# A change to a kernel

A Trainium2 kernel in raw Bass. Each change is traced through the code before it is run; then its result is given, and at the end why.

## The inputs

From the reference program:

~~~python
D_MODEL = 1024
BATCH = 1
SEQ = 512
DEPTH = 2
DEC_BATCH = 1
DEC_SEQ = 64
PAST_LEN = 1024
CHUNK = 64
HEAD_DIM = 64
A_HEADS = 4
A_WIDTH = A_HEADS * HEAD_DIM
A_BAND_CHUNKS = 8
A_WINDOW = A_BAND_CHUNKS * CHUNK
REL_MAX = 128
REL_SIZE = REL_MAX + CHUNK
B_HEADS = 8
B_WIDTH = B_HEADS * HEAD_DIM
Q_BLOCK = 128
C_GROUPS = 4
C_GROUP_W = 64
C_WIDTH = C_GROUPS * C_GROUP_W
C_CHUNK = 128
N_BRANCH = 3
P_TOTAL = 3 * A_WIDTH + 3 * B_WIDTH + B_HEADS + 2 * C_WIDTH + N_BRANCH * D_MODEL
D_FF = 2752
FFN_RES = 0.5
N_MOD = 9
RMS_EPS = 1e-6
NEG_INF = -1e30
FORGET_BIAS_INIT = 3.0
kernel_name = "hybrid_streaming_encoder_step"
_drawn_inputs = setup_inputs
def setup_inputs(seed: int = 0) -> dict:
    key = jax.random.key(seed)
    ks = jax.random.split(key, 26)
    def nrm(k, shape, s=1.0):
        return jax.random.normal(k, shape, jnp.float32) * s
    a_rows = min(A_WINDOW, PAST_LEN)
    return {
        "x_prompt": nrm(ks[0], (BATCH, SEQ, D_MODEL)),
        "x_sample": nrm(ks[1], (DEC_BATCH, DEC_SEQ, D_MODEL)),
        "c_prompt": nrm(ks[2], (BATCH, D_MODEL)),
        "c_sample": nrm(ks[3], (DEC_BATCH, D_MODEL)),
        "cache_a_k": nrm(ks[4], (DEPTH, DEC_BATCH, a_rows, A_HEADS, HEAD_DIM)),
        "cache_a_v": nrm(ks[5], (DEPTH, DEC_BATCH, a_rows, A_HEADS, HEAD_DIM)),
        "cache_b_k": nrm(ks[6], (DEPTH, DEC_BATCH, PAST_LEN, B_HEADS, HEAD_DIM)),
        "cache_b_v": nrm(ks[7], (DEPTH, DEC_BATCH, PAST_LEN, B_HEADS, HEAD_DIM)),
        "cache_b_logf": jax.nn.log_sigmoid(FORGET_BIAS_INIT + nrm(ks[8], (DEPTH, DEC_BATCH, PAST_LEN, B_HEADS))),
        "w_ada": nrm(ks[9], (DEPTH, D_MODEL, N_MOD * D_MODEL), 0.5 * D_MODEL ** -0.5),
        "b_ada": nrm(ks[10], (DEPTH, N_MOD * D_MODEL), 0.02),
        "norm_g": 1.0 + nrm(ks[11], (DEPTH, 6, D_MODEL), 0.01),
        "ffn_w1": nrm(ks[12], (DEPTH, 2, D_MODEL, 2 * D_FF), D_MODEL ** -0.5),
        "ffn_w2": nrm(ks[13], (DEPTH, 2, D_FF, D_MODEL), D_FF ** -0.5),
        "w_in": nrm(ks[14], (DEPTH, D_MODEL, P_TOTAL), D_MODEL ** -0.5),
        "b_forget": FORGET_BIAS_INIT + nrm(ks[15], (DEPTH, B_HEADS), 0.1),
        "b_gate": nrm(ks[16], (DEPTH, N_BRANCH * D_MODEL), 0.02),
        "a_rel_bias": nrm(ks[17], (DEPTH, A_HEADS, REL_SIZE), 0.5),
        "c_vnorm_g": 1.0 + nrm(ks[18], (DEPTH, C_WIDTH), 0.01),
        "c_spatial_w": nrm(ks[19], (DEPTH, C_GROUPS, C_CHUNK, C_CHUNK), C_CHUNK ** -0.5),
        "c_spatial_b": 1.0 + nrm(ks[20], (DEPTH, C_GROUPS, C_CHUNK), 0.1),
        "w_br_a": nrm(ks[21], (DEPTH, A_WIDTH, D_MODEL), A_WIDTH ** -0.5),
        "w_br_b": nrm(ks[22], (DEPTH, B_WIDTH, D_MODEL), B_WIDTH ** -0.5),
        "w_br_c": nrm(ks[23], (DEPTH, C_WIDTH, D_MODEL), C_WIDTH ** -0.5),
        "w_out": nrm(ks[24], (DEPTH, D_MODEL, D_MODEL), D_MODEL ** -0.5),
    }
def setup_inputs(seed=0):
    import zlib
    import numpy as np
    out = dict(_drawn_inputs(seed))
    spreads = {}
    factors = {'cache_b_logf': 46.388,
     'norm_g': 5.156,
     'b_gate': 8.0,
     'a_rel_bias': 3.011,
     'c_vnorm_g': 22.884,
     'cache_b_v': 3.444,
     'b_forget': 4.128}
    for name, (base, spread) in spreads.items():
        noise = np.random.default_rng([zlib.crc32(name.encode()), seed]).standard_normal(out[name].shape)
        drawn = base * np.exp(spread * noise) if base else spread * noise
        out[name] = jnp.asarray(drawn.astype(out[name].dtype))
    for name, factor in factors.items():
        out[name] = (out[name] * factor).astype(out[name].dtype)
    return out
~~~

## The kernel

This version passes the check below. Parts that the changes do not touch are left out, as marked.

~~~python
import numpy as np
import concourse.bass as bass
from concourse import mybir
F32 = mybir.dt.float32
F32R = mybir.dt.float32r
ACT = mybir.ActivationFunctionType
ALU = mybir.AluOpType
AXX = mybir.AxisListType.X
P = 128
D_MODEL = 1024
SEQ = 512
DEC = 64
# ... lines 13 to 41 left out
NCONST, NMASK = 2, 3
IDENT, ONES = range(NCONST)
# ... lines 44 to 63 left out
ADA_COLS = 256
# ... lines 65 to 76 left out
def ada_slot(l, ab, s):
    a, b = ADA_PART[l, ab]
    return range(min(b, a + 2 * s), min(b, a + 2 * s + 2))
# ... lines 80 to 180 left out
def build_program(nc, ins, outs):
# ... lines 182 to 203 left out
    w_at = arena[0]
    w_lo = sb("w_lo", [P, SLOTS, CHUNK_COLS], F32R)
    w_in = sb("w_raw", [P, SLOTS, CHUNK_COLS], at=w_at)
    ada_at = arena[0]
    ada_w = sb("ada_w", [P, 2, 4 * ADA_COLS])
    mask = sb("mask", [P, NMASK, P], at=ada_at)
    c_bias = sb("c_bias", [P, 2, P], at=ada_at + NMASK * P * 4)
    fx = sb("fx", [P, 6, NT, B_HEADS], at=ada_at + (NMASK + 2) * P * 4)
    ada_sum = sb("ada_sum", [P, ADA_COLS])
    const = sb("const", [P, NCONST, P])
    cond_s = sb("cond_silu", [P, 2 * KD + 30])
    eps_t = sb("eps", [P, 1])
    ada_all = sb("ada_all", [P, DEPTH * N_ADA, 2])
    norm_g = sb("norm_g", [P, DEPTH, 6, KD])
    pre_scale = sb("pre_scale", [P, 3, KD, 2])
    post_gate = sb("post_gate", [P, 3, KD, 2])
    r2 = sb("r2", [P, TOK])
    c_col = sb("c_col", [P, 8, 2])
    c_stat = sb("c_stat", [P, 3, NT])
    row = sb("row", [P, 3, PROBS])
    big = (arena[0] + ALIGN - 1) // ALIGN * ALIGN
    hid_hi = sb("hid_hi", [P, KF, TOK], F32R, at=big)
    hid_lo = sb("hid_lo", [P, KF - 1, TOK], F32R, at=big + KF * TOK * 4)
    sil = sb("sil", [P, KF, TOK], at=big)
    hid = sb("hid", [P, KF - 1, TOK], at=big + KF * TOK * 4)
    rms = sb("rms", [P, 3, TOK], at=big + 2 * TOK * 4)
    sq_h = sb("sq_h", [P, KD, TOK], at=big + 5 * TOK * 4)
    sq_in = sb("sq_in", [P, KD, XW], at=xl_at)
    start_bands = sb("start_bands", [P, TOK], at=big + 5 * TOK * 4)
    first_at = big + 7 * TOK * 4
    ada_first = sb("ada_first", [P, 2 * KD, 4 * ADA_COLS], at=first_at)
    cond = sb("cond", [P, KD, 2], at=first_at + 2 * KD * 4 * ADA_COLS * 4)
    o_hi = sb("o_hi", [P, KD, TOK], F32R, at=big)
    o_lo = sb("o_lo", [P, KD, TOK], F32R, at=big + KD * TOK * 4 + GAP)
    att = big + 2 * KD * TOK * 4 + GAP
    m_hi = sb("m_hi", [P, KD, TOK], F32R, at=att)
    m_lo = sb("m_lo", [P, KD, TOK], F32R, at=att + KD * TOK * 4 + GAP // 2)
    mx = att + 2 * KD * TOK * 4 + GAP // 2
    sig = sb("sig", [P, 3, TOK], at=mx)
    msum = sb("msum", [P, TOK], at=mx + 3 * TOK * 4)
    mtmp = sb("mtmp", [P, TOK], at=mx + 4 * TOK * 4)
    SC = PAST + DEC
    at = [att]
    def sa(name, shape, keep=True):
        t = sb(name, shape, at=at[0])
        if keep:
            at[0] += int(np.prod(shape[1:])) * 4
        return t
    f_rows = sa("f_rows", [B_HEADS, SEQ + SC], keep=False)
    prob = sa("prob", [P, PROBS, SC])
    prob_t = sa("prob_t", [P, 2, TOK])
    samples_t = prob_t[:, :, :].rearrange("p a n -> p (a n)")
    sp_at = at[0]
    decay_s = sa("decay_s", [P, SC])
    at[0] += SC * 4
    decay_p = sa("decay_p", [P, 2, SEQ])
    strip = sb("strip", [P, 2, STRIP], at=sp_at)
    v_tok_c = sb("v_tok_c", [P, NT, 256], at=sp_at)
    w_mix = sb("w_mix", [P, C_GROUPS, P], at=sp_at + NT * 1024)
    c_gain = sb("c_gain", [P, 256], at=sp_at + NT * 1024 + 2048)
    cache_k = sa("cache_k", [P, PAST])
    cache_v = sa("cache_v", [P, 8, P])
    q_st = sa("q_stage", [P, TOK])
    k_st = sa("k_stage", [P, TOK])
    v_st = sa("v_stage", [P, TOK])
    nxt = sa("next", [P, 3, TOK])
    v_tok = sa("v_tok", [P, NT, P])
    cache_f = sa("cache_f", [P, 8, B_HEADS])
    later_f = sa("later_f", [P, 8, B_HEADS])
    earlier_f = sa("earlier_f", [P, 4, B_HEADS])
    c_mix = sa("c_mix", [P, 2, TOK])
    logf = sa("logf", [P, NT, B_HEADS])
    b_forget = sa("b_forget", [P, B_HEADS])
    own_decay = sa("own_decay", [P, 2, P])
    b_gate = sa("b_gate", [P, 3, KD])
    assert at[0] <= nc.sbuf_usable_end
    ps = nc.alloc_psum_tensor("ps", [P, 8, 512], F32)
    pair = [ps[:, 2 * p:2 * p + 2, 0:HALF] for p in range(4)]
    sum_y = [ps[:, bank, 0:HALF] for bank in (4, 7)]
    def shifted(p):
# ... lines 284 to 289 stand in the diff
    score = [ps[:, 4, :], ps[:, 5, :]]
    turned = ps[:, 6, :]
    att_out = ps[:, 7, 0:P]
    turned_more = ps[0:DEC, 7, 256:256 + P]
    v_more = ps[0:DEC, 7, 384:384 + P]
    scratch = nc.dram_tensor("f_scratch", (DEPTH, B_HEADS, SEQ + SC), F32, kind="Internal").ap()
    def two(ap):
        return ap.rearrange("p (b n) -> p b n", b=2)
    S = lambda *a, **k: Signal(nc, *a, **k)
    raw_full = [S(f"raw_full{s}", 0, step=16) for s in range(SLOTS)]
    hi_ready = S("hi_ready", 0)
    lo_ready = S("lo_ready", 0)
    chunk_done = S("chunk_done", 0)
    acc_free = [S(f"acc_free{s}", GROUP_N[s], 1) for s in (0, 1)]
    first_full = [S(f"first_full{s}", 0, step=16) for s in range(4)]
    first_used = S("first_used", 0)
    ada_full = [S(f"ada_full{s}", 0, step=16) for s in (0, 1)]
    ada_used = S("ada_used", 0)
    ada_copied = S("ada_copied", 0)
    ada_turned = S("ada_turned", 0)
    ada_added = S("ada_added", 0)
    f2_done = S("f2_done", 0)
    alt_taken = S("alt_taken", 2)
    prod_hi = S("prod_hi", 2 * KF + KD)
    prod_lo = S("prod_lo", 2 * KF + KD)
    hid_ready = S("hid_ready", 2 * KF)
    merged = S("merged", KD)
    start_sq = S("start_sq", 0)
    start_summed = S("start_summed", 0)
    start_taken = S("start_taken", 0)
    start_stat = S("start_stat", 0)
    start_est = S("start_est", 0)
    start_folded = S("start_folded", 0)
    start_shift = S("start_shift", 0)
    post_ready = S("post_ready", 3)
    shift_high = S("shift_high", 3, 1)
    y_half = S("y_half", N_HALVES)
    sq_ready = S("sq_ready", N_PIECES)
    z_half = S("z_half", 3)
    y_added = S("y_added", N_PIECES, 2)
    sum_y_ready = S("sum_y_ready", 6)
    est_ready = S("est_ready", 6)
    h_ready = S("h_ready", 6 * len(H_GROUPS))
    x_high = S("x_high", 6 * KD)
    x_ready = S("x_ready", 6 * KD)
    sq_h_ready = S("sq_h_ready", 6 * KD)
    bands_ready = S("bands_ready", 3)
    bands_taken = S("bands_taken", 3)
    sum_h_ready = S("sum_h_ready", 3)
    est_h_ready = S("est_h_ready", 3)
    norm_made = S("norm_made", 3)
    raw_taken = S("raw_taken", 1)
    sil_ready = S("sil_ready", 2 * KF)
    g_scaled = S("g_scaled", 4)
    tail_made = S("tail_made", 2)
    tail_in = S("tail_in", 2, step=32)
    q_scaled = S("q_scaled", NP)
    v_scaled = S("v_scaled", NP)
    sig_ready = S("sig_ready", 3 * KD)
    cond_in = S("cond_in", 0, step=16)
    h_in = S("h_in", 0, step=16)
    start_in = S("start_in", 0, step=16)
    small_in = S("small_in", 0, step=16)
    roll_out = S("roll_out", 2, step=16)
    mix_in = S("mix_in", 7, step=16)
    cond_ready = S("cond_ready", 1)
    eps_ready = S("eps_ready", 1)
    nxt_full = S("nxt_full", 3)
    logits_turned = S("logits_turned", 1)
    f_neg = S("f_neg", 1)
    f_exp = S("f_exp", 1)
    f_sums_in = S("f_sums_in", 1)
    f_sums = S("f_sums", 1)
    f_rows_ready = S("f_rows_ready", 1)
    vc_turned = S("vc_turned", 1)
    vc_copied = S("vc_copied", 1)
    vc_ready = S("vc_ready", 1)
    mixed = S("mixed", 1)
    mix_ready = S("mix_ready", 1)
    strip_in = S("strip_in", A_PAIRS, step=16)
# ... lines 370 to 411 left out
    def _(sp):
        sp.dma_start(cond[:, :, :], ins["cond"]).then_inc(cond_in.sem, 16)
        sp.dma_start(h[:, :, :], ins["x"]).then_inc(h_in.sem, 16)
        for name, dst in (("const", const[:, :, :]), ("b_ada", ada_all[:, :, :])):
# ... lines 416 to 479 left out
    def _(pe):
        credits(pe, [prob_turned, o_summed])
        mm, turn_in = nc.tensor.matmul, nc.tensor.transpose
        def split_tile(out, c, t, hi, lo, cols, first, last, halves=BOTH):
            s = c % SLOTS
            wh, wl = w_hi[:, s, t * P:(t + 1) * P], w_lo[:, s, t * P:(t + 1) * P]
            for n, (w, xx) in enumerate(((wh, hi), (wh, lo), (wl, hi))):
                for b in halves[::-1] if cols is moving and n == 1 else halves:
                    width = cols(b).stop - cols(b).start
                    r = mm(ps[:, 2 * out + b, 0:width], w, xx[:, cols(b)],
                           start=first and n == 0, stop=last and n == 2)
            return r
        def tail_tile(out, c, t, halves):
            s, k = c % SLOTS, KF - 1
            for w in (w_hi, w_lo):
                for b in halves:
                    r = mm(ps[:, 2 * out + b, 0:HALF], w[:, s, t * P:(t + 1) * P], hid_hi[:, k, columns(b)],
# ... lines 497 to 513 left out
        def sum_of_y(l, j, b):
            pe.wait_ge(y_added.sem, y_added.done(l, last_piece(j, b)))
            mm(sum_y[b], const[:, ONES, :], acc_y[:, columns(b)], start=True, stop=True).then_inc(sum_y_ready.sem, 1)
        def bands_of_h(l, j, b, k0):
            pe.wait_ge(sq_h_ready.sem, sq_h_ready.done(l, x_index(j, b, k0 + BANDS - 1)))
            for n in range(BANDS):
                r = mm(pair[3][n * BAND:(n + 1) * BAND, b, :], const[:, ONES, 0:BAND], sq_h[:, k0 + n, columns(b)],
                       start=k0 == 0, stop=k0 > 0)
            if b and k0:
                r.then_inc(bands_ready.sem, 1)
        def sum_of_h(l, j):
            pe.wait_ge(bands_taken.sem, bands_taken.done(l, j))
            for b in BOTH:
                r = mm(pair[3][:, b, :], const[:, ONES, :], sq_h[:, 0, columns(b)], start=True, stop=True)
            r.then_inc(sum_h_ready.sem, 1)
        def first_group(l, ph, n):
            j = (l, n - 1) if n else (l - 1, 2)
            first = (l, n) == (0, 0)
            def some(b, group, ks):
                for k in ks:
                    pe.wait_ge(x_ready.sem, x_ready.done(l, x_index(n, b, k)))
                    for s in group:
                        r = x_half(l, ph, s, k, b)
                        if b and k == KD - 1:
                            r.then_inc(chunk_done.sem, 1)
            for s in (0, 1):
                chunk_ready(chunk(l, ph, s))
            some(0, (0, 1), (0, 1))
            chunk_ready(chunk(l, ph, 2))
            some(0, (2,), (0, 1))
            some(0, (0, 1, 2), (2,))
            if not first:
                sum_of_y(*j, 1)
            some(0, (0, 1, 2), (3, 4, 5))
            if not first:
                bands_of_h(*j, 0, 0)
            some(0, (0, 1, 2), (6, 7))
            if first:
                first_ada(FIRST_MODS[1])
                pe.wait_ge(start_shift.sem, start_shift.done(0, 0))
            for s in (0, 1):
                pair_free(l, ph, s, 0)
            for k in range(KD):
                some(1, (0, 1, 2), (k,))
                if not first and k in LATE_SUMS:
                    bands_of_h(*j, *LATE_SUMS[k])
        def start_squares():
            for k0 in (0, BANDS):
                pe.wait_ge(start_sq.sem, start_sq.done(0, k0 + BANDS - 1))
                for b in BOTH:
                    for n in range(BANDS):
                        r = mm(start_ps[n * BAND:(n + 1) * BAND, b, :], const[:, ONES, 0:BAND],
                               sq_in[:, k0 + n, columns(b)], start=k0 == 0, stop=k0 > 0)
            r.then_inc(start_summed.sem, 1)
        def start_sum():
            pe.wait_ge(start_taken.sem, start_taken.done(0, 0))
            for b in BOTH:
                r = mm(start_ps[:, b, :], const[:, ONES, :], start_bands[:, columns(b)], start=True, stop=True)
            r.then_inc(start_stat.sem, 1)
        def ada_slice(n, w, out):
            k = n % KD
            for j in range(4):
                r = mm(out[32 * j:32 * j + 32, :], cond_s[:, 2 * k:2 * k + 32], w[:, j * ADA_COLS:(j + 1) * ADA_COLS],
                       start=k == 0, stop=k == KD - 1)
            return r
        def first_ada(m):
            for n in range(m * KD, m * KD + KD):
                if n == FIRST_MODS[0] * KD + KD // 2:
                    start_sum()
                if n % (KD // 2) == 0:
                    half = first_full[n // (KD // 2)]
                    pe.wait_ge(half.sem, half.done(0, 0))
                r = ada_slice(n, ada_first[:, n, :], first_ps)
            r.then_inc(first_used.sem, 1)
            ada_turn_in(FIRST_MODS.index(m), first_turn[m])
        def ada_piece(n):
            m, k = divmod(n, KD)
            pe.wait_ge(ada_full[n % 2].sem, ada_full[n % 2].done(0, (n - RING_FROM) // 2))
            if k == 0:
                pe.wait_ge(ada_copied.sem, ada_copied.done(0, m - 1))
            ada_slice(n, ada_w[:, n % 2, :], ada_ps).then_inc(ada_used.sem, 1)
        def ada_turn_in(n, out):
            pe.wait_ge(ada_copied.sem, ada_copied.done(0, n))
            for q in (0, 1):
                r = turn_in(out[:, q * P:(q + 1) * P], ada_sum[:, q * P:(q + 1) * P], const[:, IDENT, :])
            r.then_inc(ada_turned.sem, 1)
        def ada_work(l, ab, s):
            if s and ada_slot(l, ab, s - 1) and ada_slot(l, ab, s - 1)[-1] % KD == KD - 1:
# ... lines 602 to 607 stand in the diff
            whole_chunk(l, ph, 3, 1, 1, x_hi, x_lo, moving,
                        gate=(lambda t: t == BANDS_AT and sum_of_h(*((l, n - 1) if n else (l - 1, 2))))
                        if l or n else None)
            for i in range(2, KF):
                whole_chunk(l, ph, 2 * i, 0, i - 1, x_hi, x_lo, moving)
                if i < KF - 1:
                    whole_chunk(l, ph, 2 * i + 1, 1, i, x_hi, x_lo, moving)
# ... lines 615 to 620 stand in the diff
                pair_free(l, ph, o % 2, o // 2)
                for t in f2_tiles(o):
                    c, k = chunk(l, ph, t // CHUNK_TILES), t - o * KF
                    if t % CHUNK_TILES == 0 or k == 0:
                        chunk_ready(c)
                    if o == 0:
                        pe.wait_ge(prod_lo.sem, prod_lo.done(l, at + k))
                    if k < KF - 1:
                        r = split_tile(o % 2, c, t % CHUNK_TILES, hid_hi[:, k, :], hid_lo[:, k, :], columns,
                                       k == 0, False)
                    else:
                        r = tail_tile(o % 2, c, t % CHUNK_TILES, BOTH)
                    if t % CHUNK_TILES == CHUNK_TILES - 1:
                        r.then_inc(chunk_done.sem, 1)
# ... lines 635 to 640 stand in the diff
                for t in f2_tiles(o):
                    c, k = chunk(l, ph, t // CHUNK_TILES), t - o * KF
                    if b == 0 and (t % CHUNK_TILES == 0 or k == 0):
                        chunk_ready(c)
                    if b and k == 4:
                        sum_of_y(l, n, 0)
                    if k < KF - 1:
                        r = split_tile(o % 2, c, t % CHUNK_TILES, hid_hi[:, k, :], hid_lo[:, k, :], columns,
                                       k == 0, False, (b,))
                    else:
                        r = tail_tile(o % 2, c, t % CHUNK_TILES, (b,))
                    if b == 0 and k == KF - 1:
                        r.then_inc(y_half.sem, 1)
                    if b and t % CHUNK_TILES == CHUNK_TILES - 1:
                        r.then_inc(chunk_done.sem, 1)
            if is_last(l, n):
                sum_of_y(l, n, 1)
        def out_products(l):
            for i in range(KD - 3):
                whole_chunk(l, "out", i, *y_pair(1, i), m_hi, m_lo, columns,
                            gate=(lambda t: pe.wait_ge(prod_lo.sem, prod_lo.done(l, KF + t))) if i == 0 else None)
            for b in BOTH:
                for i in OUT_HALVED:
                    c, (p, group) = chunk(l, "out", i), y_pair(1, i)
                    if b == 0:
                        chunk_ready(c)
                        if p < 2:
                            pair_free(l, "out", p, group)
                    for k in range(KD):
                        if b and i == KD - 3 and k == 5:
                            sum_of_y(l, 1, 0)
                        r = split_tile(p, c, k, m_hi[:, k, :], m_lo[:, k, :], columns, k == 0, k == KD - 1, (b,))
                    r.then_inc(chunk_done.sem if b else y_half.sem, 1)
        def project(l, T, j0, j1):
            for j in range(j0, j1):
                project_tile(l, T, j)
        def project_ahead(l, j):
            if j < (NP - 1) * TRI:
                project_tile(l, 2 + j // TRI, j % TRI)
            elif j < (NP - 1) * TRI + 2 * KD:
                project_more(l, "uc", j - (NP - 1) * TRI)
            else:
                project_more(l, "gate", j - (NP - 1) * TRI - 2 * KD)
        def project_tile(l, T, j):
            g, k = j // KD, j % KD
            c, p = chunk(l, "tri", 3 * T + g), g % 2
            if k == 0:
                chunk_ready(c)
                pair_free(l, "tri", p, T if p else 2 * T - 1 + g // 2)
            r = split_tile(p, c, k, x_hi[:, k, :], x_lo[:, k, :], moving, k == 0, k == KD - 1)
            if k == KD - 1:
                r.then_inc(chunk_done.sem, 1)
        def project_more(l, ph, j):
            s, k = j // KD, j % KD
            c = chunk(l, ph, s)
            if k == 0:
                chunk_ready(c)
                pair_free(l, ph, s, 0)
            r = split_tile(s, c, k, x_hi[:, k, :], x_lo[:, k, :], moving, k == 0, k == KD - 1)
            if k == KD - 1:
                r.then_inc(chunk_done.sem, 1)
        def projected(l, st):
            at, left = [STAGE_ENDS[st - 1] if st else LEAD], stage_work(st)
            def work():
                for _ in range(left.pop(0)):
                    project_ahead(l, at[0])
                    at[0] += 1
            return work
        def before_pairs(l):
            first_group(l, "tri", 1)
            project(l, 1, 0, BANDS_AT)
            sum_of_h(l, 0)
            project(l, 1, BANDS_AT, TURN_F_AT)
            pe.wait_ge(nxt_full.sem, nxt_full.done(l, 0))
            for t in range(NT):
                m = P if t < 4 else DEC
                r = turn_in(ps[0:m, 4, t * 8:t * 8 + 8], nxt[0:8, 2, t * P:t * P + m], const[0:8, IDENT, 0:8])
            r.then_inc(logits_turned.sem, 1)
            project(l, 1, TURN_F_AT, TURN_V_AT)
            pe.wait_ge(nxt_full.sem, nxt_full.done(l, 2))
            for t in range(NT):
                m = P if t < 4 else DEC
                for c in (0, 1):
                    at = (t % 2) * 256 + c * P
                    r = turn_in(ps[0:m, 5 + t // 2, at:at + P], nxt[:, c, t * P:t * P + m], const[:, IDENT, :])
# ... lines 726 to 728 left out
            mm(ps[0:B_HEADS, 4, 128:128 + DEC], logf[0:DEC, 4, :], mask[0:DEC, TRI_LE, 0:DEC],
               start=True, stop=True)
            pe.wait_ge(vc_copied.sem, vc_copied.done(l, 0))
            for t in range(4):
                o = ps[0:B_HEADS, 7, t * P:(t + 1) * P]
                mm(o, logf[:, t, :], mask[:, TRI_LE, :], start=True, stop=t == 0)
                if t:
                    mm(o, earlier_f[:, t, :], const[:, ONES, :], start=False, stop=True)
            for t in range(8):
                o = ps[0:B_HEADS, 5 + t // 4, (t % 4) * P:(t % 4 + 1) * P]
                r = mm(o, cache_f[:, t, :], mask[:, TRI_GT, :], start=True, stop=t == 7)
                if t < 7:
                    r = mm(o, later_f[:, t, :], const[:, ONES, :], start=False, stop=True)
# ... lines 742 to 745 left out
            for T in (0, 1):
                for hh in (0, 1):
                    g, rows = 2 * T + hh, slice(HD * hh, HD * hh + HD)
                    for n in range(4):
                        mm(ps[rows, 5 + T, n * P:(n + 1) * P], v_tok_c[:, n, g * HD:(g + 1) * HD],
                           w_mix[:, g, :], start=True, stop=True)
                    r = mm(ps[rows, 7, T * DEC:(T + 1) * DEC], v_tok_c[0:DEC, 4, g * HD:(g + 1) * HD],
# ... lines 753 to 755 left out
        def stage(l, st, cached, seg0, work):
# ... lines 757 to 775 left out
            def turn(u):
# ... lines 777 to 780 left out
                if u // 2 == SAMPLE:
# ... lines 782 to 784 left out
                    for b, w in blocks:
                        at = b % S_PART * P
                        out = turned[0:w, at:at + P] if b < 2 * S_PART else turned_more
                        r = turn_in(out, prob[:, place(SU), b * P:b * P + w], const[:, IDENT, :])
                    r.then_inc(prob_turned.sem, 1)
                    return
                for b in range(nb):
                    w = min(P, nk - b * P)
                    out = turned[0:w, b * m:(b + 1) * m]
                    r = turn_in(out, prob[0:m, place(u), b * P:b * P + w], const[0:m, IDENT, 0:m])
# ... lines 795 to 820 left out
            for t in range(NT):
                m = P if t < 4 else DEC
                out = turned[:, t * P:(t + 1) * P] if t < 4 else v_more
                r = turn_in(out, v_st[:, t * P:t * P + m], const[:, IDENT, :])
# ... lines 825 to 894 left out
    def _(act):
# ... lines 896 to 1066 left out
        def before_pairs(l):
# ... lines 1068 to 1083 left out
            for t in range(NT):
                m = P if t < 4 else DEC
                src = ps[0:m, 5 + t // 2, (t % 2) * 256:(t % 2) * 256 + 256]
                A(v_tok_c[0:m, t, :], src, ACT.Square, accum_out=c_stat[0:m, 0, t:t + 1])
            act.drain()
            for t in range(NT):
                m = P if t < 4 else DEC
                src = ps[0:m, 5 + t // 2, (t % 2) * 256:(t % 2) * 256 + 256]
# ... lines 1092 to 1098 left out
            nc.scalar.mul(f_rows[:, 0:SEQ], ps[0:B_HEADS, 7, :], -1.0)
            copy(f_rows[:, SEQ:SEQ + PAST].rearrange("p (b n) -> p b n", b=2), ps[0:B_HEADS, 5:7, :])
            nc.scalar.mul(f_rows[:, SEQ + PAST:SEQ + SC], ps[0:B_HEADS, 4, 128:128 + DEC], -1.0
# ... lines 1102 to 1219 left out
    def _(dve):
# ... lines 1221 to 1424 left out
        def ada_finish(l, ab, s):
            if s and ada_slot(l, ab, s - 1) and ada_slot(l, ab, s - 1)[-1] % KD == KD - 1:
                m = ada_slot(l, ab, s - 1)[-1] // KD
                ada_add(m, m, ada_turn)
            if ada_slot(l, ab, s) and ada_slot(l, ab, s)[-1] % KD == KD - 1:
                dve.wait_ge(ada_used.sem, ada_used.done(0, ada_slot(l, ab, s)[-1] - RING_FROM))
# ... lines 1431 to 1444 left out
        def forget(l):
# ... lines 1446 to 1449 left out
            V.tensor_copy(fx[:, 0, 0:4, :].rearrange("p t h -> p (t h)"), ps[:, 4, 0:32])
            V.tensor_copy(fx[0:DEC, 0, 4, :], ps[0:DEC, 4, 32:40])
# ... lines 1452 to 1487 left out
        def before_pairs(l):
# ... lines 1489 to 1520 left out
            for T in (0, 1):
                V.tensor_tensor(c_mix[:, T, 0:SEQ].rearrange("p (t n) -> p t n", t=4),
                                ps[:, 5 + T, :].rearrange("p (t n) -> p t n", t=4),
                                c_bias[:, T:T + 1, :].to_broadcast((P, 4, P)), ALU.add)
                r = V.tensor_tensor(c_mix[:, T, SEQ:TOK], ps[:, 7, T * DEC:(T + 1) * DEC], c_bias[:, T, 0:DEC],
# ... lines 1526 to 1742 left out
    def _(pool):
# ... lines 1744 to 1748 left out
        def ada_load(l, ab, s):
            for n in ada_slot(l, ab, s):
# ... lines 1751 to 1820 left out
def constants():
    j, k = np.arange(P)[:, None], np.arange(P)[None, :]
    out = np.zeros((P, NCONST, P), np.float32)
    out[:, IDENT] = j == k
    out[:, ONES] = 1.0
# ... lines 1826 to 1835 left out
def layout(v):
# ... lines 1837 to 1842 left out
    g["const"], g["mask"] = constants()
# ... lines 1844 to 1887 left out
    for ab, heads, n in (("a", A_HEADS, A_WIN), ("b", B_HEADS, PAST)):
# ... lines 1889 to 1912 left out
    def sample(t, heads, before=None):
# ... lines 1914 to 1923 left out
~~~

## The check

Each version is built for the chip and then run in the instruction-level simulator with its race detector on. The run must end, and the outputs must be finite and agree with the reference within bounds. A version can fail by a data race, a semaphore race, a deadlock, NaN or inf, wrong values, a read of memory that it has not written, or a refusal by the build. The simulator fills memory that was never written with NaN and refuses most reads of bytes that still belong to an earlier tile.

## Change 1, to the kernel above

~~~diff
--- before.py
+++ after.py
@@ -284,6 +284,7 @@
         return ps[:, 2 * p + 1, HALF:HALF + SH]
     ada_ps = ps[:, 6, 0:ADA_COLS]
     ada_turn = ps[:, 7, 0:ADA_COLS]
+    spare_turn = ps[:, 7, ADA_COLS:ADA_COLS + P]
     start_ps = ps[:, 5:7, 0:HALF]
     first_ps = ps[:, 7, 0:ADA_COLS]
     first_turn = [ps[:, 7, ADA_COLS:2 * ADA_COLS], ps[:, 1, 0:ADA_COLS]]
@@ -602,6 +603,8 @@
                 ada_turn_in(ada_slot(l, ab, s - 1)[-1] // KD, ada_turn)
             for n in ada_slot(l, ab, s):
                 ada_piece(n)
+        def turned_ones():
+            turn_in(spare_turn, const[:, ONES, :], const[:, IDENT, :])
         def ffn(l, ab, n):
             ph = "f1" + ab
             first_group(l, ph, n)
@@ -615,6 +618,8 @@
                 if i == 2 and (l or n):
                     pe.wait_ge(norm_made.sem, norm_made.done(*((l, n - 1) if n else (l - 1, 2))))
                 ada_work(l, ab, i - 2)
+                if not ada_slot(l, ab, i - 2):
+                    turned_ones()
             ph = "f2" + ab
             at = 0 if ab == "a" else KF + KD
             for o in range(KD - 1):
@@ -635,6 +640,7 @@
                     elif k == KF - 1:
                         r.then_inc(f2_done.sem, 1)
                 ada_work(l, ab, F1_SLOTS + o)
+                turned_ones()
             o = KD - 1
             pair_free(l, ph, o % 2, o // 2)
             for b in BOTH:
~~~

### Trace

1. The diff, hunk by hunk.
- Hunk 1 adds `spare_turn = ps[:, 7, ADA_COLS:ADA_COLS + P]`: PSUM bank 7, fp32 columns 256:384.
- Hunk 2 adds `turned_ones()`: one TensorE transpose of `const[:, ONES, :]` into `spare_turn`, with no wait and no increment.
- Hunk 3 calls it in the `f1` loop after `ada_work(l, ab, i - 2)` when that slot is empty.
- Hunk 4 calls it in the `f2` loop after every `ada_work(l, ab, F1_SLOTS + o)`, for o = 0 to 6.

2. Is the new instruction legal? Both inputs are [128, 128] fp32 in SBUF, and the output is 128 fp32 columns, 512 bytes, inside one 2 KiB bank. Identity and ones are written by `constants()` and loaded at the start, and earlier transposes and sums already read them. No operand objection remains.

3. Which bytes overlap? With TOK = 512 + 64 = 576, the two column halves give HALF = 288. So `pair[3]` and `sum_y[1]` cover bank 7 columns 0:288, and columns 256:288 are shared with `spare_turn`. `ada_turn` is bank 7 columns 0:256: no shared byte, but the same bank and all four quadrants.

4. Can the transpose overwrite the sums of h? `sum_of_h` writes `pair[3]` at chunk 3. At i == 2, for `l or n`, PE executes `pe.wait_ge(norm_made.sem, ...)` before `ada_work`. The norm is made from the estimate of those sums, so the sums have been consumed. For (0, 0) there is no such sum. The late `sum_of_y(l, n, 1)` follows the last `turned_ones` on PE, and matmuls start and complete in program order. The overlap of columns 256:288 closes here.

5. Can it disturb an accumulation? The `f1` chunks and `f2` tiles in these loops use pairs 0 and 1, banks 0 to 3. `ada_slice` accumulates in `ada_ps`, bank 6. Clearing written bits in bank 7 therefore hits no open group, and nothing reads the ones as a value.

6. Who else touches bank 7 in these loops? On PE, `ada_work` begins with `ada_turn_in(..., ada_turn)` when slot s-1 ended a module, that is when its last n satisfies `% KD == KD - 1`. It waits for `ada_copied`, writes columns 0:256 by two transposes, and increments `ada_turned`. On VectorE, `ada_finish` for the same s runs `ada_add(m, m, ada_turn)`. Its body is left out, but its last argument is the bank 7 result.

7. Does PE wait for that read before the new transpose? Take slots of two pieces and KD = 8. A module ends every fourth slot, for instance n = 30, 31. In the next slot PE runs `ada_turn_in`, then the pieces n = 32, 33 if the part continues, then perhaps `turned_ones`. `ada_piece(32)` waits on `ada_full[0]`, and because k == 0 on `ada_copied.done(0, 3)`, the copy that preceded the turn. Piece 33 waits only on `ada_full[1]`. Neither implies that VectorE finished the add: the buffers free on PE's own `ada_used`, so far as the lines show.

8. Does the `if not ada_slot(...)` condition avoid it in `f1`? When a part ends at a module boundary b, slot s-1 holds b-2 and b-1, and slot s is `range(b, b)`, empty. `ada_work` still executes `ada_turn_in` for the finished module, and the empty slot is exactly where `turned_ones` follows at once. PE order is: two transposes to columns 0:256, increment `ada_turned`, transpose to columns 256:384. If this slot lies in `f2`, the unconditional call has the same order.

9. Does the hidden `ADA_PART` avoid every such slot? Its values are left out. The last ring module must still be turned by an `ada_work` call, the only printed caller with `ada_turn`, and after the last piece that call has an empty slot. Whether in `f1` or `f2`, it is followed by `turned_ones`.

10. Is disjointness of columns enough? The Trainium skill's PSUM page says two engines on the same bank × quadrant at once collide even at disjoint columns, that the hardware does not arbitrate, and that guards must go by bank. Here a TensorE write and a VectorE read cover all quadrants of bank 7, released by the same increment and ordered by nothing. The old code is guarded because the next `ada_turn_in` waits for a later `ada_copied`, which VectorE posts after its add.

11. Other failures: no semaphore count changes, so no hang or semaphore race arises, and no SBUF grows. The finding is the unordered bank 7 access after the final turn of a part, plus any turn that falls in an `f2` slot. The forecast is a data race reported as a PSUM bank conflict between `turned_ones` and the add from `ada_turn`; the remaining doubt is the unprinted part of `ada_add`.

Verdict before the run: it fails with a data race (chance of passing: 12 in 100).

### Result

The version failed with a data race.

~~~text
PsumBankConflict: PSUM bank conflict (core 0): PE WRITE(ps) and the earlier DVE READ(ps) both use PSUM bank 7, partitions 0-31, and nothing orders them: the earlier instruction is DVE instruction #253 and engine PE is only synchronized with DVE instructions through #250.
Prior Instruction I-26563 : DVE TensorTensor wait:S[ada_turned]>=7 out=[dt.float32@ada_all_69_set+96:[[288, 128], [1, 16]]] in=[dt.float32@ps_set+3584:[[4096, 128], [32, 4], [128, 2], [1, 2]], dt.float32@ada_all_69_set+96:[[288, 128], [1, 16]]] op=AluOpType.add  update:S[ada_added]++1
Current Instruction I-3745 :  PE Matmult out=[dt.float32@ps_set+3840:[[4096, 128], [1, 128]]] in=[dt.float32@const_66_set:[[256, 128], [1, 128]], dt.float32@const_66_set+128:[[256, 128], [1, 128]]] start_tensor_calc=True stop_tensor_calc=True is_transpose=True tile_size=(128, 128) tile_position=(0, 0) 
~~~

## Trying a fix

Steps 7 to 10 found this fault: the message's unordered DVE TensorTensor, waiting `ada_turned` >= 7, reads `ada_turn`; PE, synchronized with DVE only through #250, writes `spare_turn` in bank 7. The repair must wait on `ada_added` for the latest turn before each `turned_ones`, also after mid-module slots.

~~~diff
--- before.py
+++ after.py
@@ -604,5 +604,7 @@
             for n in ada_slot(l, ab, s):
                 ada_piece(n)
-        def turned_ones():
+        def turned_ones(l, ab, s):
+            turned_mods = ada_slot(l, ab, max(s - 1, 0)).start // KD
+            pe.wait_ge(ada_added.sem, ada_added.done(0, turned_mods - 1))
             turn_in(spare_turn, const[:, ONES, :], const[:, IDENT, :])
         def ffn(l, ab, n):
@@ -618,7 +620,7 @@
                 if i == 2 and (l or n):
                     pe.wait_ge(norm_made.sem, norm_made.done(*((l, n - 1) if n else (l - 1, 2))))
+                if not ada_slot(l, ab, i - 2):
+                    turned_ones(l, ab, i - 2)
                 ada_work(l, ab, i - 2)
-                if not ada_slot(l, ab, i - 2):
-                    turned_ones()
             ph = "f2" + ab
             at = 0 if ab == "a" else KF + KD
@@ -640,6 +642,6 @@
                     elif k == KF - 1:
                         r.then_inc(f2_done.sem, 1)
+                turned_ones(l, ab, F1_SLOTS + o)
                 ada_work(l, ab, F1_SLOTS + o)
-                turned_ones()
             o = KD - 1
             pair_free(l, ph, o % 2, o // 2)
~~~

Each transpose now precedes its slot's turn and waits for the add of every module turned by the previous slot, so VectorE has left bank 7. `ada_turn_in` already waits at this position for that slot's copy, so a deadlock is unlikely. The remaining risk is the count: `ada_added` likely rises once per module, the first two included, as the add waiting for 7 and writing at offset 96 = 6 * 16 suggests. Unprinted readers of bank 7 could still show. Chance of passing: 83 in 100.

The patched version passed the check.

The run confirms that waiting on `ada_added` orders the bank 7 accesses and ends without deadlock; it was not run on a chip. The patch cures the fault and keeps every transpose, but moves it ahead of `ada_work`. The wait and the move were run together, so the run does not show what either does alone. That `ada_added` rises once per module was a guess. "that slot's copy" should read the copy of the module ended in the previous slot. Neither moved call was tested alone.

## Why change 1 failed

The rule, from the message and the Trainium skill's PSUM page, is that two engines must be ordered per bank and quadrant, even where their columns are disjoint.

Before the change, the next `ada_turn_in` waits for a later `ada_copied`, which likely follows the add because `ada_finish` calls `ada_add` ahead of its wait on `ada_used`. The `sum_of_y` writes to the bank wait on `y_added`; the lines that post it are left out.

A chip could be harmed (not run): the skill page states that such an overlap raises `PSUM_COLLISION` and that colliding reads mostly get wrong data. If the transpose and the add overlap in time, that could corrupt `ada_all`.

The trace in hindsight. The forecast before the first run was right. Steps 8 and 10 decided it, and both hold in this: an empty slot puts `turned_ones` directly after `ada_turn_in`, and disjoint columns do not help.

Step 10 is false in "released by the same increment": only the add waits on `ada_turned`; the transpose has no wait and merely follows on PE. Step 3 omitted that `spare_turn` also lies inside `first_turn[0]`, columns 256:512; the message does not concern that pair. Step 10 also gave an incomplete reason for the old code's safety: after the last turn of a part, PE writes bank 7 again through `sum_of_y(..., 1)` before any later `ada_turn_in`, and that write waits on `y_added`, not on `ada_copied`.

Steps 7 to 9 rested on the left-out `ADA_PART`, and step 9's "must still be turned" was a guess. The message settles that an unprotected turn exists, but does not show whether the slot is in `f1` or `f2`, or whether it is empty. The patched version passed with one wait for both loops, so it does not show that either.

To carry over. When an unwaited TensorE write is added to a PSUM bank, list every VectorE or ScalarE access, read or write, to the same bank and quadrants, and find the wait that orders each one before or after the TensorE write. Disjoint columns do not replace that wait.
